# A change to a kernel

A Trainium2 kernel in raw Bass. Each change is traced through the code before it is run; then its result is given, and at the end why.

## The inputs

From the reference program:

~~~python
D_MODEL = 1024
BATCH = 1
SEQ = 512
DEPTH = 2
BLOCK = 128
A_WIDTH = D_MODEL // 2
A_HEAD_DIM = 64
A_HEADS = A_WIDTH // A_HEAD_DIM
A_KV_HEADS = A_HEADS // 4
WINDOW = 128
B_WIDTH = D_MODEL - A_WIDTH
SSM_GROUP = 16
SSM_GROUPS = B_WIDTH // SSM_GROUP
SSM_STATE = 64
DT_MIN = 0.001
DT_MAX = 0.1
C_WIDTH = D_MODEL
C_HEADS = A_HEADS
C_HEAD_DIM = C_WIDTH // C_HEADS
C_KV_HEADS = C_HEADS // 4
IDX_HEADS = 8
IDX_DIM = 64
TOPK_MAX = 256
NUM_BUCKETS = 32
REL_MAX_DIST = 1024
EPS = 1e-6
NEG_INF = -1e30
EVEN_SPLITS = (A_WIDTH, A_KV_HEADS * A_HEAD_DIM, A_KV_HEADS * A_HEAD_DIM, A_WIDTH, B_WIDTH, B_WIDTH)
ODD_SPLITS = (C_WIDTH, C_KV_HEADS * C_HEAD_DIM, C_KV_HEADS * C_HEAD_DIM, C_WIDTH,
              IDX_HEADS * IDX_DIM, IDX_DIM, IDX_HEADS)
N_EVEN = (DEPTH + 1) // 2
N_ODD = DEPTH // 2
HEAD_DIM = 64
N_HEADS_TOTAL = D_MODEL // HEAD_DIM
N_MEM_HEADS = 4
N_MIX_HEADS = N_HEADS_TOTAL - N_MEM_HEADS
D_MIX = N_MIX_HEADS * HEAD_DIM
MEM_TOKENS = 256
D_FF = 2816
def setup_inputs(seed=0):
    out = dict(first_inputs(seed))
    for name, value in second_inputs(seed + 1).items():
        if name != "x":
            out[name + "_2"] = value
    return out
def setup_inputs(seed=0):
    import zlib
    import numpy as np
    out = dict(_drawn_inputs(seed))
    spreads = {}
    factors = {'norm_g': 3.103,
     'ev_q_norm_g': 8.0,
     'ev_k_norm_g': 8.0,
     'ev_sinks': 4.864,
     'ev_ssm_log_dt': 3.827,
     'ev_ssm_a_re': 200.0,
     'ev_ssm_a_im': 3.757,
     'ev_ssm_b_re': 4.757,
     'ev_ssm_b_im': 4.728,
     'ev_ssm_c_re': 4.676,
     'ev_ssm_c_im': 4.864,
     'ev_glu_b': 8.0,
     'od_q_norm_g': 8.0,
     'od_k_norm_g': 8.0,
     'norm_mem_2': 4.65,
     'conv_b_2': 18.815,
     'norm_ffn_2': 3.645,
     'b_forget_2': 54.024}
    for name, (base, spread) in spreads.items():
        noise = np.random.default_rng([zlib.crc32(name.encode()), seed]).standard_normal(out[name].shape)
        drawn = base * np.exp(spread * noise) if base else spread * noise
        out[name] = __import__('jax').numpy.asarray(drawn.astype(out[name].dtype))
    for name, factor in factors.items():
        out[name] = (out[name] * factor).astype(out[name].dtype)
    return out
~~~

## The kernel

This version passes the check below. Parts that the changes do not touch are left out, as marked.

~~~python
import math
from contextlib import ExitStack
import numpy as np
import concourse.bass as bass
from concourse import mybir
F32 = mybir.dt.float32
F32R = mybir.dt.float32r
BF16 = mybir.dt.bfloat16
I32 = mybir.dt.int32
ALU = mybir.AluOpType
ACT = mybir.ActivationFunctionType
P = 128
S = 512
T = S // P
D = 1024
KD = D // P
# ... lines 17 to 20 left out
AH, AD, AKV = 8, 64, 2
# ... lines 22 to 24 left out
G, GH, GP = 32, 16, 64
# ... lines 26 to 32 left out
BX = 640
C_NORM_G, C_MIX, C_MEM, C_FFN, C_GLU, C_SKIP, C_EQ, C_EK, C_OQ, C_OK = 0, 16, 32, 48, 64, 72, 76, 77, 78, 79
C_CONV = 80
C_COLS = C_CONV + 2 * 176
RAW, SPLIT, SLOT, PIECE = 2, 3, 2048, 512
class Signal:
    def __init__(self, ctx, nc, name):
        self.s = ctx.enter_context(nc.semaphore(name))
        self.base = 0
    def at(self, n):
        return self.base + n
# ... lines 44 to 48 left out
    def at(self, n):
        return self.base + n
class Weights:
    def __init__(self, ctx, nc):
        self.slots = []
        self.raw = ctx.enter_context(nc.sbuf_tensor("w_raw", [P, RAW, SLOT], F32))
        self.hi = ctx.enter_context(nc.sbuf_tensor("w_hi", [P, SPLIT, SLOT], F32R))
        self.lo = ctx.enter_context(nc.sbuf_tensor("w_lo", [P, SPLIT, SLOT], F32R))
        self.loaded = [ctx.enter_context(nc.semaphore(f"w_loaded{i}")) for i in range(RAW)]
# ... lines 58 to 63 stand in the diff
        self.need = []
    def add(self, kk, nn, pieces):
        self.slots.append((kk, nn, pieces))
        r = (len(self.slots) - 1) % RAW
        self.arrived[r] += 16 * len(pieces)
        self.need.append(self.arrived[r])
    def load(self, sp, until):
        for n in range(self.sent, min(len(self.slots), until + RAW + SPLIT)):
            kk, nn, pieces = self.slots[n]
            if n >= RAW:
                sp.wait_ge(self.split_done, n - RAW + 1)
            dst = self.raw[:, n % RAW, 0:kk * nn].rearrange("p (k n) -> p k n", k=kk)
            for c, src in pieces:
                sp.dma_start(dst[:, :, c:c + src.shape[2]], src).then_inc(self.loaded[n % RAW], 16)
            self.sent = n + 1
    def split(self, pool, until):
        for n in range(self.cut, min(len(self.slots), until + SPLIT)):
            kk, nn, _ = self.slots[n]
            size = kk * nn
            raw, hi, lo = self.raw[:, n % RAW, 0:size], self.hi[:, n % SPLIT, 0:size], self.lo[:, n % SPLIT, 0:size]
# ... lines 84 to 89 stand in the diff
            pool.wait_ge(self.hi_done, n + 1)
            for c in range(0, size, PIECE):
                ins = pool.tensor_tensor(lo[:, c:min(c + PIECE, size)], raw[:, c:min(c + PIECE, size)], hi[:, c:min(c + PIECE, size)].bitcast(F32), ALU.subtract)
            ins.then_inc(self.split_done, 1)
            self.cut = n + 1
    def parts(self, n):
        kk, nn, _ = self.slots[n]
        view = lambda t: t[:, n % SPLIT, 0:kk * nn].rearrange("p (k n) -> p k n", k=kk)
        return view(self.hi), view(self.lo)
def block_kernel(nc, t, out):
    ctx = ExitStack()
    with ctx:
        sb = lambda name, shape, dt=F32: ctx.enter_context(nc.sbuf_tensor(name, shape, dt))
        sig = lambda name: Signal(ctx, nc, name)
        W = Weights(ctx, nc)
        def tiles(w, k0, kk):
            return w[k0 * P:(k0 + kk) * P, :].rearrange("(k p) n -> p k n", p=P)
        def wide(w, c0, width, kd=KD):
            first = len(W.slots)
# ... lines 109 to 111 left out
            return first
        def deep(w, k_first, k_tiles):
            first = len(W.slots)
# ... lines 115 to 118 left out
            return first
# ... lines 120 to 122 left out
        w_ev_u = [wide(ev, u0, 128), wide(ev, u0 + 128, 128), wide(ev, u0 + 256, 256)]
# ... lines 124 to 131 left out
        for half in range(2):
# ... lines 133 to 145 left out
        def deep_half(w, half, k_first, k_tiles):
            first = len(W.slots)
# ... lines 148 to 150 left out
            return first
        w_od_out = [deep_half(t["od_w_out"][0], 0, 0, KD), 0]
        w_mem_k, w_mem_v, w_q, w_k, w_v, w_qm, w_out = ([0, 0] for _ in range(7))
        HALF = FC // 2
# ... lines 155 to 159 left out
        for layer in range(2):
# ... lines 161 to 173 left out
            for part in range(2):
                first = len(W.slots)
# ... lines 176 to 182 left out
        x_hi = sb("x_hi", [P, KD, S], F32R)
        x_lo = sb("x_lo", [P, KD, S], F32R)
        col = sb("col", [P, C_COLS])
        ident = sb("ident", [P, P])
# ... lines 187 to 192 left out
        ps = ctx.enter_context(nc.psum_tensor("ps", [P, 8, 512], F32))
        bias_rows = nc.dram_tensor("bias_rows", [2, AH, BX], F32, kind="Internal")
        dve_link, act_link = sig("dve_link"), sig("act_link")
        def linker(eng, link):
            def run(ins):
                link.passed(1)
                ins.then_inc(link.s, 1)
# ... lines 200 to 203 left out
        sem = lambda name: ctx.enter_context(nc.semaphore(name))
        counts = {}
        def tally(name, total):
            s, base = counts[name] if name in counts else (sem(name), 0)
            counts[name] = (s, base + total)
            return Tally(s, base)
        out_groups = [(0, 4), (4, 4)]
        KB = 1024
        def product(pe, o, w, x, start, stop, token_major):
            for i, (a, b) in enumerate(((w[0], x[0]), (w[0], x[1]), (w[1], x[0]))):
                l, r = (b, a) if token_major else (a, b)
                mm = pe.matmul(o, l, r, start=start and i == 0, stop=stop and i == 2)
            return mm
        class Out:
# ... lines 218 to 222 left out
            def part(self, pe, half, g, tile, ks=None):
                k0, kk = self.groups[g]
                hi, lo = W.parts(self.slots[half][g])
# ... lines 226 to 237 left out
            def last_half(self, pe):
                n = len(self.groups)
                for g in range(n - 2):
                    pe.wait_ge(W.split_done, self.slots[1][g] + 1)
# ... lines 242 to 244 left out
                pe.wait_ge(W.split_done, self.slots[1][-2] + 1)
                for tile in range(2):
                    self.part(pe, 1, n - 2, tile)
                pe.wait_ge(W.split_done, self.slots[1][-1] + 1)
# ... lines 249 to 256 left out
        class Seam:
# ... lines 258 to 261 left out
            def bank(self, k):
                return ps[:, self.banks[k // 2], (k % 2) * 256:(k % 2) * 256 + 256]
            def x(self, v, k, half):
                return v[:, k, 256 * half:256 * half + 256]
            def turn(self, pe, tile):
                pe.wait_ge(self.scaled.s, self.scaled.at(tile + 1))
                for k in range(KD):
                    mm = pe.transpose(self.bank(k)[:, (tile % 2) * P:(tile % 2) * P + P], self.normed[:, tile % 2, k * P:(k + 1) * P],
                                      ident[:, :])
                    if tile % 2 == 1 and k % 2 == 1:
                        mm.then_inc(self.turned.s, 1)
            def begin(self, pe, slot, banks, half, n=P):
                hi, lo = W.parts(slot)
                for k in range(KD):
                    pe.wait_ge(self.x_ready.s, self.x_ready.at(KD * half + k + 1))
                    for j, bank in enumerate(banks):
                        mm = product(pe, ps[0:n, bank, 256 * half:256 * half + 256], [v[:, k, j * P:j * P + n] for v in (hi, lo)],
                                     [self.x(v, k, half) for v in (x_hi, x_lo)], k == 0, k == KD - 1, False)
                return mm
            def tensor(self, pe, first, banks, n=P):
# ... lines 282 to 285 left out
                self.turn(pe, 0)
                self.turn(pe, 1)
                out_.last_tile(pe, T - 1)
                self.begin_both(pe, first, banks, n)
            def begin_both(self, pe, first, banks, n=P):
                pe.wait_ge(W.split_done, first + 1)
                self.begin(pe, first, banks[0:2], 0)
                self.turn(pe, 2)
                self.turn(pe, 3)
                pe.wait_ge(W.split_done, first + 2)
                self.begin(pe, first + 1, banks[2:], 0, n)
                self.begin(pe, first, banks[0:2], 1).then_inc(W.used, 1)
                self.begin(pe, first + 1, banks[2:], 1, n).then_inc(W.used, 1)
            def preload(self, act):
                linker(act, act_link)(act.activation(seam_stat[:, 0, 0:1], eps_col[:, 0:1], ACT.Sqrt))
            def scalar(self, act):
                link = linker(act, act_link)
                normed = self.normed
                def scaled(tile):
                    act.wait_ge(self.out.added.s, self.out.added.at(4 + tile + 1))
                    if tile >= 2:
                        act.wait_ge(self.turned.s, self.turned.at(4 if tile == 3 else 1))
                    link(act.activation(normed[:, tile % 2, :], h[:, tile, :], ACT.Square, accum_out=seam_stat[:, 0, tile:tile + 1]))
                    act.activation(seam_stat[:, 1, tile:tile + 1], seam_stat[:, 0, tile:tile + 1], ACT.Sqrt, scale=1.0 / D,
                                   bias=eps_col[:, 0:1]).then_inc(self.rooted.s, 1)
                    act.wait_ge(self.inverted.s, self.inverted.at(tile + 1))
                    act.activation(normed[:, tile % 2, :], h[:, tile, :], ACT.Copy,
                                   scale=seam_stat[:, 2, tile:tile + 1]).then_inc(self.scaled.s, 1)
                def hi(half):
                    for k in range(4, KD):
                        act.wait_ge(self.turned.s, self.turned.at(4 * half + k // 2 + 1))
                        act.activation(self.x(x_hi, k, half), self.bank(k), ACT.Copy,
                                       scale=col[:, self.gain + k:self.gain + k + 1]).then_inc(self.hi_ready.s, 1)
                for tile in range(3):
                    scaled(tile)
                hi(0)
                scaled(3)
                hi(1)
            def vector(self, dve):
# ... lines 325 to 328 left out
                def low(k, half):
                    if k >= 4:
                        dve.wait_ge(self.hi_ready.s, self.hi_ready.at(4 * half + (2 if k < 6 else 4)))
                    gain = col[:, self.gain + k:self.gain + k + 1]
                    dve.scalar_tensor_tensor(self.x(x_lo, k, half), self.bank(k), gain, self.x(x_hi, k, half).bitcast(F32),
                                             ALU.mult, ALU.subtract).then_inc(self.x_ready.s, 1)
                def high_low(k, half):
                    dve.wait_ge(self.turned.s, self.turned.at(4 * half + k // 2 + 1))
                    link(dve.tensor_scalar(self.x(x_hi, k, half), self.bank(k), col[:, self.gain + k:self.gain + k + 1], None, ALU.mult))
                    low(k, half)
# ... lines 339 to 344 left out
                high_low(0, 0)
                high_low(1, 0)
                inverse(2)
                high_low(2, 0)
                high_low(3, 0)
                low(4, 0)
                low(5, 0)
                add(3)
                low(6, 0)
                low(7, 0)
                inverse(3)
                for k in range(4):
                    high_low(k, 1)
                for k in range(4, KD):
                    low(k, 1)
        class Entry(Seam):
# ... lines 361 to 393 stand in the diff
            def scalar(self, act, cols_in):
                link = linker(act, act_link)
# ... lines 396 to 402 stand in the diff
                                   bias=eps_col[:, 0:1]).then_inc(self.rooted.s, 1)
                def scaled(tile):
                    act.wait_ge(self.inverted.s, self.inverted.at(tile + 1))
# ... lines 406 to 412 stand in the diff
                squared(0)
                rooted(0)
# ... lines 415 to 427 stand in the diff
                link = linker(dve, dve_link)
                def inverse(tile):
# ... lines 430 to 444 stand in the diff
                                         accum_out=seam_stat[:, 0, 1:2]).then_inc(self.second_squared, 1)
                inverse(0)
                inverse(1)
                dve.wait_ge(self.inverted.s, self.inverted.at(2))
# ... lines 449 to 466 stand in the diff
            C = S // Q
            N = 4 * T
            def __init__(self):
                self.at = at_a
                place = at_a
                self.normed = place("a_normed", 30, [P, 2, D])
# ... lines 473 to 490 left out
                self.par, self.raw = place("s_par", 90.5, [P, 8, ST]), place("s_raw", 91.25, [P, 3, ST])
# ... lines 492 to 498 left out
                self.y_hi, self.y_lo = place("y_hi", 30, [P, 4, S], F32R), place("y_lo", 38, [P, 4, S], F32R)
                self.gb, self.val, self.gat = place("gate_b", 46, [P, 4, S]), place("glu_val", 54, [P, 4, S]), place("glu_gate", 22, [P, 4, S])
                self.window = place("window", 68, [P, AH, 2 * P])
                self.L, self.PT = place("a_L", 76, [P, 4, 2 * P]), place("a_PT", 80, [P, 2, 7 * P])
                self.stat = soft_stat
                self.bucket, self.rel = place("bucket", 0, [NB, BX]), place("rel", 2.5, [NB, AH])
# ... lines 505 to 510 stand in the diff
                    sem("a_" + n) for n in ("window_in", "h_in", "sin_asked", "sin_ready", "b_ready", "b_spread"))
                self.c_ready, self.c_spread, self.turns_ready, self.table_ready, self.last_window_in = (
                    sem("a_" + n) for n in ("c_ready", "c_spread", "turns_ready", "table_ready", "last_window_in"))
                self.v_made, self.stacked, self.v_free, self.X_ready, self.y_made, self.y_ready, self.gelu_done = (
                    sem("a_" + n) for n in ("v_made", "stacked", "v_free", "X_ready", "y_made", "y_ready", "gelu_done"))
                self.split_y, self.block_done, self.evacuated, self.squared, self.sq_summed, self.root_ready = (
                    sem("a_" + n) for n in ("split_y", "block_done", "evacuated", "squared", "sq_summed", "root_ready"))
                self.inv_ready, self.spread, self.spread_free, self.scored, self.logged, self.expd = (
                    sem("a_" + n) for n in ("inv_ready", "spread", "spread_free", "scored", "logged", "expd"))
                self.scaled, self.turned, self.copied, self.summed, self.freed, self.glu_summed = (
                    sem("a_" + n) for n in ("scaled", "turned", "copied", "summed", "freed", "glu_summed"))
                self.glu_ready, self.joined, self.ga_ready, self.half_ready = (
                    sem("a_" + n) for n in ("glu_ready", "joined", "ga_ready", "half_ready"))
                self.y_high, self.att_high, self.x_high, self.made, self.valued, self.tanh_ready, self.gate_read = (
                    sem("a_" + n) for n in ("y_high", "att_high", "x_high", "made", "valued", "tanh_ready", "gate_read"))
                self.x_in = [sem(f"a_x_in{i}") for i in range(T)]
                self.first = Entry(C_NORM_G, (0, 1, 2, 3), self.normed, self.x_in)
                b = []
                for i, (slot, j) in enumerate(((w_ev_u[0], 0), (w_ev_u[1], 0), (w_ev_u[2], 0), (w_ev_u[2], 1))):
# ... lines 530 to 536 left out
                def operand(k):
                    if k < 4:
                        return self.att_hi[:, k, :], self.att_lo[k][:, :]
                    return x_hi[:, k, :], x_lo[:, k, :]
# ... lines 541 to 546 left out
                self.gate_at = {m: s for s, parts in self.gate_fill.items() for m, k in parts if k == 4}
# ... lines 548 to 579 left out
            def load_tables(self, act):
                for dst, src, arrival in ((self.rel[:, :], "rel_bias", self.rel_in), (self.bucket[:, :], "c_bucket", self.rel_in),
                                          (self.neg[:, :, :], "c_neg_rows", self.rel_in), (ident[:, :], "c_ident", self.ident_in),
                                          (col[:, :], "l_cols", self.cols_in), (self.raw[:, :, :], "l_ssm", self.ssm_in)):
# ... lines 584 to 592 left out
            def tensor(self, pe):
                def dense(m):
# ... lines 595 to 598 left out
                    if slot == "t":
                        k, part = divmod(j, 2)
                        pe.wait_ge(self.b_spread, 8)
                        for b in range(4):
                            c0 = k * P + 32 * b
                            for power in range(4):
                                pad = self.bb if power == 0 else self.ca[:, 5 - power, :, :]
                                r = slice(96 - 32 * power, 128 - 32 * power)
                                mm = pe.matmul(ps[r, bank, b * P:(b + 1) * P], pad[:, part, c0:c0 + 32], ident[:, :], start=True, stop=True)
# ... lines 608 to 612 left out
                    if slot == "v":
                        pe.wait_ge(self.evacuated, self.unit(w_ev_v, 0) + 1)
                        for tile in range(T):
                            mm = pe.transpose(ps[:, bank, tile * P:(tile + 1) * P], self.vt[:, tile * P:(tile + 1) * P], ident[:, :])
                        mm.then_inc(self.block_done, 1)
                        return
                    if j == 0:
                        pe.wait_ge(W.split_done, slot + 1)
# ... lines 621 to 672 left out
                def spread(i):
                    if i == 0:
                        pe.wait_ge(self.inv_ready, 1)
                        pe.wait_ge(self.evacuated, self.unit("t", 7) + 1)
                    if i >= 2:
                        pe.wait_ge(self.spread_free, i - 1)
                    for tile in range(T):
                        for e in range(2):
                            c = 12 * tile + 2 * i + e
# ... lines 682 to 690 stand in the diff
                    dense(m)
                pe.wait_ge(self.sum_in, 16)
                sq_sum(0)
                sq_sum(1)
                for m in range(7, 16):
                    dense(m)
# ... lines 697 to 719 left out
            def dense_part(self, pe, m, k0, k1):
                slot, j, bank = self.units[m]
                hi, lo = W.parts(slot)
                for k in range(k0, k1):
                    mm = product(pe, ps[:, bank, :], [v[:, k, j * P:(j + 1) * P] for v in (hi, lo)], [v[:, k, :] for v in xs],
# ... lines 725 to 729 left out
            def attend(self, pe):
# ... lines 731 to 742 left out
                def turn(s):
                    _, qb = self.steps[s]
                    k0, k1 = self.keys(qb)
                    if s == 0:
                        pe.wait_ge(self.y_ready, 2)
                    if s >= 2:
                        pe.wait_ge(self.copied, s - 1)
                    for e in range(2):
                        pe.wait_ge(self.scaled, 2 * s + e + 1)
                        for i in range(k1 - k0):
                            c0 = e * (k1 - k0) * P + i * P
                            mm = pe.transpose(ps[:, 2 + 2 * (s % 2), c0:c0 + P], self.L[:, (2 * s + e) % 4, i * P:(i + 1) * P], ident[:, :])
                    mm.then_inc(self.turned, 1)
# ... lines 756 to 767 left out
                def gated(n):
                    half, i = divmod(n, 4)
                    slot = w_glu + half
                    if i == 0:
                        pe.wait_ge(W.split_done, slot + 1)
# ... lines 773 to 778 left out
                    hi, lo = W.parts(slot)
# ... lines 780 to 783 left out
                def gate_part(m, k):
                    slot, j, bank = self.units[m]
                    if k == 0 and j == 0:
                        pe.wait_ge(W.split_done, slot + 1)
# ... lines 788 to 794 left out
                for s in range(self.N):
# ... lines 796 to 806 left out
                    if s == self.N - 1:
                        pe.wait_ge(W.split_done, out_.slots[0][0] + 1)
# ... lines 809 to 816 left out
                pe.wait_ge(W.split_done, out_.slots[0][1] + 1)
# ... lines 818 to 832 left out
            def scalar(self, act):
# ... lines 834 to 905 left out
                for kv in range(2):
                    for e in range(2):
                        ins = act.activation(self.k[64 * e:64 * e + 64, kv, :], ps[64 * kv:64 * kv + 64, bank, :], ACT.Copy)
                ins.then_inc(self.evacuated, 1)
# ... lines 910 to 938 left out
            def soft(self, act):
# ... lines 940 to 949 left out
                def copy(s):
# ... lines 951 to 955 left out
                    act.wait_ge(self.turned, s + 1)
# ... lines 957 to 966 left out
                def glu(n):
# ... lines 968 to 972 left out
                    if half == 0:
                        act.activation(self.val[:, i, :], ps[:, 7 - 2 * (n % 2), :], ACT.Identity,
                                       bias=col[:, C_GLU + n:C_GLU + n + 1]).then_inc(self.glu_ready, 1)
# ... lines 976 to 987 left out
                def x_high(i):
                    act.wait_ge(self.valued, i + 1)
                    act.activation(x_hi[:, 4 + i, :], self.val[:, i, :], ACT.Copy).then_inc(self.x_high, 1)
# ... lines 991 to 1006 left out
                    if s in (1, 2):
                        y_high(2 * s - 2)
                        y_high(2 * s - 1)
                for i in range(4):
                    x_high(i)
                att_high(3)
# ... lines 1013 to 1018 stand in the diff
                    dve.wait_ge(self.rel_in, 48)
                    dve.wait_ge(self.bias_made, 1)
                    for a, root in enumerate((CD ** 0.5, AD ** 0.5)):
                        dve.scalar_tensor_tensor(self.brow[:, a, 0:512], ps[0:AH, 6, :], root, self.neg[:, a, 0:512], ALU.mult, ALU.add)
                        ins = dve.scalar_tensor_tensor(self.brow[:, a, 512:BX], ps[0:AH, 7, 0:BX - 512], root, self.neg[:, a, 512:BX],
                                                       ALU.mult, ALU.add)
                    ins.then_inc(self.brow_ready, 1)
# ... lines 1026 to 1044 left out
                self.first.vector(dve, self.cols_in, bias_tables)
                dt, a_re, a_im = (self.raw[:, i, :] for i in range(3))
# ... lines 1047 to 1059 left out
                tt(par[:, 1, :], r(10), r(11), ALU.subtract)
# ... lines 1061 to 1079 left out
                tt(r(21), r(21), r(22), ALU.subtract)
# ... lines 1081 to 1083 left out
                def times(dst, src, re, im, sign):
                    by_h = lambda x: x.unsqueeze(1).unsqueeze(3).to_broadcast([P, 2, ST, GH])
                    parts = lambda x: x.rearrange("p a (j h) -> p a j h", h=GH)
                    a, z = ps[:, 7, :].rearrange("p (a x) -> p a x", a=2), self.cm[:, :, :]
                    dve.tensor_tensor(parts(a), parts(src), by_h(re), ALU.mult)
                    link(dve.tensor_tensor(parts(z), parts(src), by_h(im), ALU.mult))
                    dve.tensor_tensor(dst[:, 0, :], a[:, 0, :], z[:, 1, :], ALU.subtract if sign > 0 else ALU.add)
                    return dve.tensor_tensor(dst[:, 1, :], a[:, 1, :], z[:, 0, :], ALU.add if sign > 0 else ALU.subtract)
# ... lines 1092 to 1101 left out
                for k in range(4):
# ... lines 1103 to 1107 left out
                    dve.tensor_tensor(w, w, ps[:, 7, :], ALU.subtract).then_inc(self.turns_ready, 1)
# ... lines 1109 to 1116 left out
                def chunk_states(k):
# ... lines 1118 to 1134 left out
                    for src, dst in ((t0, e0), (t2, e1)):
                        for b in range(4):
                            j = 4 * k + b
                            ins = dve.tensor_tensor_scan(by_j(dst)[:, b, :], par[:, 6, j:j + 1].to_broadcast([P, self.C]), by_j(src)[:, b, :],
# ... lines 1139 to 1153 left out
                def head_scale(i):
                    x = self.q[:, i, :] if i < 4 else self.k[:, i - 4, :]
                    gain = C_EQ if i < 4 else C_EK
# ... lines 1157 to 1176 left out
            def weigh(self, dve):
                link = linker(dve, dve_link)
                def logits(s):
# ... lines 1180 to 1184 left out
                    for e in range(2):
                        hd, u = 2 * pair + e, (2 * s + e) % 4
                        if s >= 2:
                            dve.wait_ge(self.turned, s - 1)
# ... lines 1189 to 1192 left out
                def scaled(s):
                    pair, qb = self.steps[s]
                    k0, k1 = self.keys(qb)
                    w = (k1 - k0) * P
                    u = 2 * s % 4
                    x = self.stat[:, u:u + 2, :]
                    dve.wait_ge(self.expd, 2 * s + 2)
                    link(dve.tensor_tensor(x[:, :, 1:2], x[:, :, 1:2], x[:, :, 3:4], ALU.add))
                    link(dve.reciprocal(x[:, :, 2:3], x[:, :, 1:2]))
                    for e in range(2):
                        dve.tensor_scalar(self.L[:, u + e, 0:w], self.L[:, u + e, 0:w], x[:, e, 2:3], None, ALU.mult).then_inc(self.scaled, 1)
# ... lines 1204 to 1208 left out
                def att_low(pair):
                    dve.wait_ge(self.att_high, pair + 1)
                    dve.tensor_tensor(self.att_lo[pair][:, :], self.ga[pair][:, :], self.att_hi[:, pair, :].bitcast(F32),
                                      ALU.subtract).then_inc(self.made, 1)
# ... lines 1213 to 1225 left out
                def x_low(i):
                    dve.wait_ge(self.x_high, i + 1)
                    dve.tensor_tensor(x_lo[:, 4 + i, :], self.val[:, i, :], x_hi[:, 4 + i, :].bitcast(F32),
                                      ALU.subtract).then_inc(self.joined, 1)
                by_time = lambda x: x.rearrange("p (c s) -> p s c", s=self.Q)
                by_step = lambda x: x.rearrange("p (s c) -> p s c", s=self.Q)
                def y_low(k):
                    dve.wait_ge(self.y_high, k + 1)
                    dve.tensor_tensor(by_time(self.y_lo[:, k, :]), by_step(self.u[:, k, :]), by_time(self.y_hi[:, k, :].bitcast(F32)),
                                      ALU.subtract).then_inc(self.split_y, 1)
                dve.wait_ge(self.sink_in, 16)
                link(dve.tensor_scalar(neg_sink[:, :], neg_sink[:, :], -1.0, None, ALU.mult))
                dve.tensor_scalar(glu_half[:, 0:4], col[:, C_GLU + 4:C_GLU + 8], 0.5, None, ALU.mult).then_inc(self.half_ready, 1)
# ... lines 1239 to 1275 left out
        def at(name, kb, shape, dt=F32):
            return at_a(name, 10 + kb, shape, dt)
        class OddLayer:
# ... lines 1279 to 1288 left out
            def __init__(self, seam, out_):
# ... lines 1290 to 1302 left out
                self.causal_in, self.far_in = sem("o_causal_in"), [sem("o_far_in0"), sem("o_far_in1")]
                self.block_done, self.evacuated, self.wi_turned, self.wi_ready = (
                    sem("o_" + n) for n in ("block_done", "evacuated", "wi_turned", "wi_ready"))
                self.dotted, self.seen_ready, self.seen_used, self.squared, self.sq_summed = (
                    sem("o_" + n) for n in ("dotted", "seen_ready", "seen_used", "squared", "sq_summed"))
                self.root_ready, self.inv_ready, self.spread, self.spread_free = (
                    sem("o_" + n) for n in ("root_ready", "inv_ready", "spread", "spread_free"))
                self.scored, self.logged, self.expd, self.scaled = (sem("o_" + n) for n in ("scored", "logged", "expd", "scaled"))
                self.turned, self.copied, self.summed, self.freed, self.made = (
                    sem("o_" + n) for n in ("turned", "copied", "summed", "freed", "made"))
                self.tanh_ready, self.gate_read = sem("o_tanh_ready"), sem("o_gate_read")
# ... lines 1314 to 1336 left out
            def scores_of(self, qb):
                first = (qb - 1) * (qb + 2) // 2
# ... lines 1339 to 1351 left out
            def tensor(self, pe):
                def dense(m, k0=0, k1=KD):
                    slot, j, bank = self.units[m]
                    if k0 == 0:
# ... lines 1356 to 1360 left out
                        if j == 0:
                            pe.wait_ge(W.split_done, slot + 1)
                    hi, lo = W.parts(slot)
# ... lines 1364 to 1433 left out
            def attend(self, pe):
# ... lines 1435 to 1447 left out
                def turn(u):
                    _, qb = self.steps[u]
                    pe.wait_ge(self.scaled, u + 1)
                    if u >= 2:
                        pe.wait_ge(self.copied, u - 1)
                    for i in range(qb + 1):
                        mm = pe.transpose(ps[:, 4 + u % 2, i * P:(i + 1) * P], self.L[:, u % 4, i * P:(i + 1) * P], ident[:, :])
                    mm.then_inc(self.turned, 1)
# ... lines 1456 to 1469 left out
                for u in range(n):
# ... lines 1471 to 1475 left out
                    if u in self.OUT:
# ... lines 1477 to 1479 left out
                        if i == 0:
                            pe.wait_ge(W.split_done, out_.slots[0][0] + 1)
# ... lines 1482 to 1490 left out
                pe.wait_ge(W.split_done, out_.slots[0][1] + 1)
# ... lines 1492 to 1497 left out
            def scalar(self, act):
# ... lines 1499 to 1512 left out
                def seen(n):
                    qb, _ = self.pairs[n]
# ... lines 1515 to 1550 left out
            def soft(self, act):
                def probs(u):
                    _, qb = self.steps[u]
# ... lines 1554 to 1557 left out
                def copy(u):
# ... lines 1559 to 1561 left out
                    act.wait_ge(self.turned, u + 1)
# ... lines 1563 to 1577 left out
            def vector(self, dve):
# ... lines 1579 to 1614 left out
                for i in range(10):
                    x, gain = self.qk[:, i, :], C_OK if i < 2 else C_OQ
# ... lines 1617 to 1620 left out
            def weigh(self, dve):
# ... lines 1622 to 1633 left out
                def scaled(u):
                    _, qb = self.steps[u]
                    w = (qb + 1) * P
                    x = self.stat[:, u % 4, :]
                    dve.wait_ge(self.expd, u + 1)
                    link(dve.reciprocal(x[:, 2:3], x[:, 1:2]))
                    dve.tensor_scalar(self.L[:, u % 4, 0:w], self.L[:, u % 4, 0:w], x[:, 2:3], None, ALU.mult).then_inc(self.scaled, 1)
# ... lines 1641 to 1658 left out
                def low(hd):
                    hi, lo = self.operand(hd)
                    dve.tensor_tensor(lo, self.gate[:, hd, :], hi.bitcast(F32), ALU.subtract).then_inc(self.made, 1)
# ... lines 1662 to 1685 left out
        HALF = FC // 2
# ... lines 1687 to 1690 left out
        normed = at("normed", 48, [P, 2, D])
        class Memory:
# ... lines 1693 to 1701 left out
            def bank(self, k):
                return ps[:, self.Y[k // 2], (k % 2) * MT:(k % 2) * MT + MT]
            def gain(self, l, k):
# ... lines 1705 to 1729 left out
            def tensor(self, pe):
# ... lines 1731 to 1736 left out
                for l in range(2):
                    for j in range(4):
# ... lines 1739 to 1745 left out
                        hi, lo = W.parts(slot)
# ... lines 1747 to 1772 left out
        class Mixer:
            SEQ = (0, 1, "m0", "m1", 2, 3, 4, 5)
            N = 8 * T
            def __init__(self, layer):
# ... lines 1777 to 1812 left out
                def turned(slot, dst, j0):
# ... lines 1814 to 1882 left out
            def dense(self, pe, m, k0, k1):
                slot, kind, j, bank, _ = self.blocks[m]
# ... lines 1885 to 1890 left out
                hi, lo = W.parts(slot)
# ... lines 1892 to 1900 left out
            def tensor(self, pe):
                layer, out_ = self.layer, self.out
                def scores(s):
# ... lines 1904 to 1924 left out
                    for b in blocks:
                        c, w = self.column(p, b), self.keys(p, b) * P
                        for e in range(2):
                            q_, k_, _ = self.head(p, e)
# ... lines 1929 to 1938 left out
                def turn(s):
                    _, p, qb = self.steps[s]
                    if s == 0:
                        pe.wait_ge(self.evacuated.s, self.evacuated.at(self.first_v + 3))
                    for e in range(2):
                        pe.wait_ge(self.scaled.s, self.scaled.at(2 * s + e + 1))
                        if s >= 1:
                            pe.wait_ge(self.copied.s, self.copied.at(2 * (s - 1) + e + 1))
                        for i in range(self.keys(p, qb)):
                            mm = pe.transpose(ps[:, 2 + e, i * P:(i + 1) * P], self.L[:, (2 * s + e) % 4, i * P:(i + 1) * P], ident[:, :])
                        mm.then_inc(self.turned.s, 1)
# ... lines 1950 to 2004 left out
            def scalar(self, act):
                link = linker(act, act_link)
                def swap(i, x):
                    if i >= 1:
                        act.wait_ge(self.swap_free, i)
                    for q in range(4):
                        ins = act.activation(ps[32 * q:32 * q + 32, 5, :], x[32 * (q ^ 1):32 * (q ^ 1) + 32, :], ACT.Copy,
# ... lines 2012 to 2032 left out
                def probs(s):
                    _, p, qb = self.steps[s]
# ... lines 2035 to 2062 left out
            def vector(self, dve):
                link, layer = linker(dve, dve_link), self.layer
                def logits(s):
                    _, p, qb = self.steps[s]
# ... lines 2067 to 2082 left out
                def scaled(s):
                    _, p, qb = self.steps[s]
                    w = self.keys(p, qb) * P
                    for e in range(2):
                        u = (2 * s + e) % 4
                        dve.wait_ge(self.expd.s, self.expd.at(2 * s + e + 1))
                        link(dve.reciprocal(self.stat[:, u, 2:3], self.stat[:, u, 1:2]))
                        dve.tensor_scalar(self.L[:, u, 0:w], self.L[:, u, 0:w], self.stat[:, u, 2:3], None, ALU.mult).then_inc(self.scaled.s, 1)
                def finish(i):
                    p = self.SEQ[i]
                    dve.wait_ge(self.summed.s, self.summed.at(2 * (i + 1)))
                    hi, lo = self.out.operand(6 + int(p[1]) if isinstance(p, str) else p)
# ... lines 2095 to 2134 left out
        class ConvFFN:
# ... lines 2136 to 2156 left out
            def up(self, pe, u):
# ... lines 2158 to 2160 left out
                hi, lo = W.parts(slot)
# ... lines 2162 to 2208 left out
            def vector(self, dve):
                link, cv = linker(dve, dve_link), self.cv
                def conv(u):
                    dve.wait_ge(self.base_ready.s, self.base_ready.at(2 * u + 2))
                    for back, j in ((1, 1), (2, 0)):
                        for half in range(2):
                            o = cv[:, u % 4, half, back:S]
                            ins = dve.scalar_tensor_tensor(o, ps[:, self.up_bank(u % HALF, half), 0:S - back], self.tap(j, half, u), o,
# ... lines 2217 to 2222 left out
                def join(u):
                    _, i = self.units[u]
# ... lines 2225 to 2302 left out
        with stage() as b:
            @b.sync
            def _(sp):
# ... lines 2306 to 2321 left out
            def _(pool):
# ... lines 2323 to 2325 left out
            def _(pe):
# ... lines 2327 to 2338 left out
            def _(act):
# ... lines 2340 to 2351 left out
            def _(dve):
# ... lines 2353 to 2422 left out
~~~

## The check

Each version is built for the chip and then run in the instruction-level simulator with its race detector on. The run must end, and the outputs must be finite and agree with the reference within bounds. A version can fail by a data race, a semaphore race, a deadlock, NaN or inf, wrong values, a read of memory that it has not written, or a refusal by the build. The simulator fills memory that was never written with NaN and refuses most reads of bytes that still belong to an earlier tile. The race detector takes semaphore waits and drains, with what follows from them, as order. Queue order serves between TensorE's matmuls and transposes, except in the row-tile case below; on another engine it does not order a compute instruction's write after an earlier compute instruction's read, whatever the distance. It also counts as data races, when nothing orders them, two engines on one PSUM bank and 32-partition quadrant, reads included; two matmuls from different row tiles of one tiling mode into one bank and quadrant; and two Pool instructions in which different Q7 cores both read or both write the same 16 partitions, the cores being counted from each operand's start partition. A wait on an engine's compute instruction covers its earlier compute instructions. Most reads of SBUF or PSUM bytes last written under another tensor's name are refused, padding included.

## Change 1, to the kernel above

~~~diff
--- before.py
+++ after.py
@@ -58,6 +58,7 @@
         self.hi_done = ctx.enter_context(nc.semaphore("w_hi_done"))
         self.split_done = ctx.enter_context(nc.semaphore("w_split_done"))
         self.used = ctx.enter_context(nc.semaphore("w_used"))
+        self.first_hi, self.first_half = ctx.enter_context(nc.semaphore("w_first_hi")), ctx.enter_context(nc.semaphore("w_first_half"))
         self.sent = 0
         self.cut = 0
         self.arrived = [0] * RAW
@@ -84,6 +85,24 @@
             pool.wait_ge(self.loaded[n % RAW], self.need[n])
             if n >= SPLIT:
                 pool.wait_ge(self.used, n - SPLIT + 1)
+            if n < 3:
+                half = size // 2
+                for c in range(0, half, PIECE):
+                    ins = pool.tensor_scalar(hi[:, c:c + PIECE], raw[:, c:c + PIECE], 1.0, 1.0, ALU.mult, ALU.mult)
+                ins.then_inc(self.first_hi, 1)
+                pool.wait_ge(self.first_hi, n + 1)
+                for c in range(0, half, PIECE):
+                    ins = pool.tensor_tensor(lo[:, c:c + PIECE], raw[:, c:c + PIECE], hi[:, c:c + PIECE].bitcast(F32), ALU.subtract)
+                ins.then_inc(self.first_half, 1)
+                for c in range(half, size, PIECE):
+                    ins = pool.tensor_scalar(hi[:, c:c + PIECE], raw[:, c:c + PIECE], 1.0, 1.0, ALU.mult, ALU.mult)
+                ins.then_inc(self.hi_done, 1)
+                pool.wait_ge(self.hi_done, n + 1)
+                for c in range(half, size, PIECE):
+                    ins = pool.tensor_tensor(lo[:, c:c + PIECE], raw[:, c:c + PIECE], hi[:, c:c + PIECE].bitcast(F32), ALU.subtract)
+                ins.then_inc(self.split_done, 1)
+                self.cut = n + 1
+                continue
             for c in range(0, size, PIECE):
                 ins = pool.tensor_scalar(hi[:, c:min(c + PIECE, size)], raw[:, c:min(c + PIECE, size)], 1.0, 1.0, ALU.mult, ALU.mult)
             ins.then_inc(self.hi_done, 1)
@@ -361,33 +380,40 @@
             def __init__(self, gain, banks, normed, arrived):
                 self.gain, self.banks, self.normed = gain, banks, normed
                 self.rooted, self.inverted, self.scaled = tally("norm_rooted", T), tally("norm_inverted", T), tally("norm_scaled", T - 1)
-                self.turned, self.hi_ready, self.x_ready = tally("norm_turned", 8), tally("norm_hi", 8), tally("norm_x", 2 * KD)
+                self.turned, self.hi_ready, self.x_ready = tally("norm_turned", 8), tally("norm_hi", 2 * KD), tally("norm_x", 2 * KD)
                 self.arrived, self.second_squared, self.second_scaled = arrived, sem("entry_squared"), sem("entry_scaled")
-            def turn(self, pe, tile):
-                if tile == 1:
+            def turn_two(self, pe, first):
+                pe.wait_ge(self.scaled.s, self.scaled.at(3 if first else 1))
+                if first == 0:
                     pe.wait_ge(self.second_scaled, 1)
-                else:
-                    pe.wait_ge(self.scaled.s, self.scaled.at(max(tile, 1)))
                 for k in range(KD):
-                    mm = pe.transpose(self.bank(k)[:, (tile % 2) * P:(tile % 2) * P + P], self.normed[:, tile % 2, k * P:(k + 1) * P],
-                                      ident[:, :])
-                    if tile % 2 == 1 and k % 2 == 1:
+                    for tile in (first, first + 1):
+                        mm = pe.transpose(self.bank(k)[:, (tile % 2) * P:(tile % 2) * P + P], self.normed[:, tile % 2, k * P:(k + 1) * P],
+                                          ident[:, :])
+                    if k % 2 == 1:
                         mm.then_inc(self.turned.s, 1)
             def tensor(self, pe, banks_free):
-                self.turn(pe, 0)
-                self.turn(pe, 1)
+                self.turn_two(pe, 0)
                 for i in range(2):
-                    pe.wait_ge(W.split_done, w_ev_u[i] + 1)
-                    self.begin(pe, w_ev_u[i], (4 + i,), 0)
-                self.turn(pe, 2)
-                self.turn(pe, 3)
+                    hi, lo = W.parts(w_ev_u[i])
+                    for k in range(KD):
+                        if k == 0:
+                            pe.wait_ge(W.first_half, w_ev_u[i] + 1)
+                        if k == KD // 2:
+                            pe.wait_ge(W.split_done, w_ev_u[i] + 1)
+                        pe.wait_ge(self.x_ready.s, self.x_ready.at(k + 1))
+                        product(pe, ps[:, 4 + i, 0:256], [v[:, k, :] for v in (hi, lo)], [self.x(v, k, 0) for v in (x_hi, x_lo)],
+                                k == 0, k == KD - 1, False)
+                self.turn_two(pe, 2)
                 for i in range(2):
                     self.begin(pe, w_ev_u[i], (4 + i,), 1).then_inc(W.used, 1)
-                pe.wait_ge(W.split_done, w_ev_u[2] + 1)
+                pe.wait_ge(W.first_half, w_ev_u[2] + 1)
                 pe.wait_ge(banks_free, 1)
                 hi, lo = W.parts(w_ev_u[2])
                 for j in range(2):
                     for k in range(KD):
+                        if j == 0 and k == KD // 2:
+                            pe.wait_ge(W.split_done, w_ev_u[2] + 1)
                         mm = product(pe, ps[:, 6 + j, :], [v[:, k, j * P:(j + 1) * P] for v in (hi, lo)], [v[:, k, :] for v in xs],
                                      k == 0, k == KD - 1, False)
                 mm.then_inc(W.used, 1)
@@ -396,7 +422,7 @@
                 def squared(tile):
                     act.wait_ge(self.arrived[tile], 16)
                     if tile >= 2:
-                        act.wait_ge(self.turned.s, self.turned.at(4 if tile == 3 else 1))
+                        act.wait_ge(self.turned.s, self.turned.at(4))
                     link(act.activation(self.normed[:, tile % 2, :], h[:, tile, :], ACT.Square, accum_out=seam_stat[:, 0, tile:tile + 1]))
                 def rooted(tile):
                     act.activation(seam_stat[:, 1, tile:tile + 1], seam_stat[:, 0, tile:tile + 1], ACT.Sqrt, scale=1.0 / D,
@@ -406,7 +432,7 @@
                     act.activation(self.normed[:, tile % 2, :], h[:, tile, :], ACT.Copy,
                                    scale=seam_stat[:, 2, tile:tile + 1]).then_inc(self.scaled.s, 1)
                 def hi(half):
-                    for k in range(4, KD):
+                    for k in range(KD):
                         act.wait_ge(self.turned.s, self.turned.at(4 * half + k // 2 + 1))
                         act.activation(self.x(x_hi, k, half), self.bank(k), ACT.Copy,
                                        scale=col[:, self.gain + k:self.gain + k + 1]).then_inc(self.hi_ready.s, 1)
@@ -415,13 +441,13 @@
                 act.wait_ge(self.second_squared, 1)
                 rooted(1)
                 scaled(0)
+                act.wait_ge(cols_in, 16)
+                hi(0)
                 squared(2)
                 rooted(2)
-                act.wait_ge(cols_in, 16)
-                hi(0)
-                scaled(2)
                 squared(3)
                 rooted(3)
+                scaled(2)
                 scaled(3)
                 hi(1)
             def vector(self, dve, cols_in, between):
@@ -430,15 +456,10 @@
                     dve.wait_ge(self.rooted.s, self.rooted.at(tile + 1))
                     dve.reciprocal(seam_stat[:, 2, tile:tile + 1], seam_stat[:, 1, tile:tile + 1]).then_inc(self.inverted.s, 1)
                 def low(k, half):
-                    if k >= 4:
-                        dve.wait_ge(self.hi_ready.s, self.hi_ready.at(4 * half + (2 if k < 6 else 4)))
+                    dve.wait_ge(self.hi_ready.s, self.hi_ready.at(KD * half + k + 1))
                     gain = col[:, self.gain + k:self.gain + k + 1]
                     dve.scalar_tensor_tensor(self.x(x_lo, k, half), self.bank(k), gain, self.x(x_hi, k, half).bitcast(F32),
                                              ALU.mult, ALU.subtract).then_inc(self.x_ready.s, 1)
-                def high_low(k, half):
-                    dve.wait_ge(self.turned.s, self.turned.at(4 * half + k // 2 + 1))
-                    link(dve.tensor_scalar(self.x(x_hi, k, half), self.bank(k), col[:, self.gain + k:self.gain + k + 1], None, ALU.mult))
-                    low(k, half)
                 dve.wait_ge(self.arrived[1], 16)
                 second = self.normed[:, 1, :]
                 dve.tensor_tensor_reduce(out=second, in0=h[:, 1, :], in1=h[:, 1, :], scale=1.0, scalar=0.0, op0=ALU.mult, op1=ALU.add,
@@ -449,18 +470,12 @@
                 dve.wait_ge(self.second_squared, 1)
                 dve.tensor_scalar(second, h[:, 1, :], seam_stat[:, 2, 1:2], None, ALU.mult).then_inc(self.second_scaled, 1)
                 dve.wait_ge(cols_in, 16)
-                high_low(0, 0)
-                high_low(1, 0)
+                for k in range(KD):
+                    low(k, 0)
                 inverse(2)
-                high_low(2, 0)
-                high_low(3, 0)
-                for k in range(4, KD):
-                    low(k, 0)
                 inverse(3)
                 between()
-                for k in range(4):
-                    high_low(k, 1)
-                for k in range(4, KD):
+                for k in range(KD):
                     low(k, 1)
         class EvenLayer:
             Q = 4
@@ -505,6 +520,7 @@
                 self.neg, self.brow = place("neg_rows", 2.75, [AH, 2, BX]), place("brow", 7.75, [AH, 2, BX])
                 self.ident_in, self.cols_in, self.ssm_in, self.bc_in, self.rel_in, self.sink_in = (
                     sem("a_" + n) for n in ("ident_in", "cols_in", "ssm_in", "bc_in", "rel_in", "sink_in"))
+                self.zero_ready = sem("a_zero_ready")
                 self.time_in, self.sum_in, self.eps_ready, self.zeroed, self.bias_made, self.brow_ready, self.rows_stored = (
                     sem("a_" + n) for n in ("time_in", "sum_in", "eps_ready", "zeroed", "bias_made", "brow_ready", "rows_stored"))
                 self.window_in, self.h_in, self.sin_asked, self.sin_ready, self.b_ready, self.b_spread = (
@@ -682,9 +698,14 @@
                             mm = pe.matmul(ps[64 * e:64 * e + 64, 2 + 4 * (i % 2), tile * P:(tile + 1) * P],
                                            self.inv[:, c:c + 1].to_broadcast([P, 64]), ident[:, :], start=True, stop=True)
                     mm.then_inc(self.spread, 1)
+                zero = x_lo[:, KD - 1, :].bitcast(F32)
+                pe.wait_ge(self.zero_ready, 1)
+                for _ in range(5):
+                    pe.matmul(ps[:, 6, :], zero[:, 0:P], zero, start=True, stop=True)
                 pe.wait_ge(self.rel_in, 48)
                 pe.matmul(ps[0:AH, 6, :], self.rel[:, :], self.bucket[:, 0:512], start=True, stop=True)
                 pe.matmul(ps[0:AH, 7, 0:BX - 512], self.rel[:, :], self.bucket[:, 512:BX], start=True, stop=True).then_inc(self.bias_made, 1)
+                pe.matmul(ps[:, 5, :], zero[:, 0:P], zero, start=True, stop=True)
                 pe.wait_ge(self.ident_in, 16)
                 self.first.tensor(pe, self.brow_ready)
                 for m in range(4, 7):
@@ -1013,6 +1034,7 @@
             def vector(self, dve):
                 link = linker(dve, dve_link)
                 R, par = self.R, self.par
+                dve.memset(x_lo[:, KD - 1, :].bitcast(F32), 0.0).then_inc(self.zero_ready, 1)
                 dve.memset(eps_col[:, :], EPS).then_inc(self.eps_ready, 1)
                 dve.memset(pih_col[:, :], math.pi / 2)
                 def bias_tables():
~~~

### Trace

1. The hunks, in order.
 - Weights: new semaphores `first_hi`, `first_half`; slots 0..2 are split in two halves on Pool (SBUF `raw`, `hi`, `lo`).
 - Entry: `hi_ready` tally 8 to 16; `turn` becomes `turn_two`; `tensor` waits on `first_half` at k=0 and `split_done` at k=4.
 - Entry.scalar: `turned` threshold, all eight `hi`, new order. Entry.vector: `high_low` is gone, `low` waits per k.
 - EvenLayer: `zero_ready`; five fp32 matmuls of zeros into bank 6 and one into bank 5; a DVE memset of `x_lo[:, 7, :]` as F32.

2. Pool split, slots 0..2. `w_ev_u` is built from widths 128, 128, 256 with kd=KD=8, so sizes are 1024, 1024, 2048 if these are the first slots; the waits `w_ev_u[i] + 1` on `first_half` need indices 0, 1, 2. The `Weights` lines before them (120 to 122) are left out, but `ev` is bound there and the diff's `n < 3` fits. Halves are 512, 512, 1024, all multiples of PIECE=512, so no slice overruns. Trip n=0: hi[0:512], `first_hi`=1, wait 1, lo[0:512], `first_half`=1, hi[512:1024], `hi_done`=1, wait 1, lo, `split_done`=1. Trip n=2: two pieces each half, counts 3. Later n=3 waits `hi_done` 4 after 3 increments: consistent. Each subtraction reads hi written by the same partitions and waits anyway. A half in flat k-major order is k 0..3, matching KD//2=4.

3. Does `first_half` cover both hi and lo of k 0..3? Its increment is on the last lo piece, and a wait on an engine's compute instruction covers its earlier compute instructions. `split_done` covers the rest. PE reads k=4 after the second wait. Closed. Pool writing hi[512:] while PE reads hi[0:512] touches different bytes.
 Two Pool instructions on different cores over the same 16 partitions: every operand starts at partition 0, so the cores match. Closed.

4. `turn_two(0)`: waits `scaled` at 1 and `second_scaled` 1. For k, tiles 0 and 1 go into `bank(k)`: `banks[k//2]`, columns (k%2)*256 + tile*128. After odd k, `turned` rises: 4 in all. `turn_two(2)` waits `scaled` at 3. Scalar's `scaled` runs for tiles 0, 2, 3: counts 1, 2, 3, and T-1=3 is the tally. Closed for counts.
 Transposes start=True clearing a bank's bits: nothing accumulates there.

5. PSUM bank conflict in the first half: PE transposes k=2,3 into bank 1 while ACT reads bank 0 after `turned` 1 (k=0,1 done). ACT `hi(0)` reads bank k//2, and DVE `low(k)` reads the same bank. Do ACT and DVE read one bank at once? DVE `low(0)` waits `hi_ready` at 1, that is, only after ACT's k=0. ACT then goes straight to k=1: `self.bank(1)` is `ps[:, banks[0], 256:512]`, the same 2 KiB bank 0. DVE `low(0,0)` reads `bank(0)` = bank 0, columns 0:256.
 Question: does anything order ACT's read k=1 against DVE's read k=0? ACT at k=1 waits only `turned.at(4*half + 0 + 1)`, already met. DVE at low(0) waits `hi_ready.at(KD*half + k + 1)` = 1, released when ACT k=0 finishes. So ACT reading `bank(1)` and DVE reading `bank(0)` overlap in time on one bank, all four quadrants. The Trainium skill's PSUM page says that two engines on one bank and quadrant collide, reads against reads included, whether or not the columns are disjoint.

6. Was this pair ordered before? The old `low` waited `4 * half + (2 if k < 6 else 4)`: for k=4,5 both ACT reads of bank 2 finished before DVE touched bank 2, and k=6,7 likewise for bank 3; k<4 was DVE alone. That rounding to the pair is what the removed line held. The new per-k wait drops it. A later wait cannot help: ACT's k=1 has no wait upon DVE at all, and DVE's low(0) needs only 1. For k=1: DVE waits 2, ACT is on bank 1 by then. So the unordered pairs are (ACT k=1, DVE k=0), (3,2), (5,4), (7,6), in both halves.

7. Could left-out lines order them? `hi`, `low`, and `x` stand in full in the diff, `bank` in the printed Seam. `Entry` uses `banks` (0,1,2,3); `banks[k // 2]` gives one bank for two k. Nothing hidden between `hi` trips. DVE may reach `low(0)` late, since it waits `cols_in` and `second_scaled`; these precede turning, so DVE is already waiting when k=0 finishes. The overlap is then real as well as unordered.

8. The remaining places. Second half: `turn_two(2)` on PE overwrites bank 0..3. It is preceded by PE waits on `x_ready` 1..8, so DVE's reads of half 0 are done, and ACT's hi reads are done before those. Ordered. ACT `squared(2)` waits `turned` at 4, so PE has finished reading normed. `rooted(2)`, `rooted(3)` come before `scaled(2)`; DVE inverse(2), inverse(3) follow low(k,0), which need `hi_ready` 8, given by `hi(0)` earlier. No cycle. `scaled(2)` overwrites normed after its own `squared(2)`: `link` raises a semaphore, and the chain `rooted`, DVE `inverted`, wait on `inverted` orders it.

9. `zero`: DVE memset writes x_lo[:, 7, :] under F32 bitcast, `zero_ready` 1, PE waits. FP32 moving operand 512 columns, 2 KiB in bank 6: legal. DVE `low(7,0)` later rewrites it; PE's last zero matmul (bank 5) needs ordering: `low` waits on `hi_ready`, then `turned`, incremented by PE after those matmuls. Ordered. Bank 5 is later started with start=True; bank 6's `rel` matmul starts with start=True on the same queue. `spread`-like earlier use of these banks does not exist yet. `between()` on DVE reads banks 6,7 after `bias_made`.

10. `between()` reading bank 6/7 while PE writes 4, 5: separate banks; PE's use of 6, 7 waits `banks_free`. Closed.

11. Weighing: counts, halves, zeros and deadlock all close. The fault is in step 5: ACT's `hi(k+1)` and DVE's `low(k)` read one PSUM bank with nothing between, certain to be unordered on each even k. The race detector counts reads on a shared bank and quadrant, so the forecast is a data race in the entry's first half, at bank 0.

Verdict before the run: it fails with a data race (chance of passing: 5 in 100).

### Result

The version failed with a data race.

~~~text
PsumBankConflict: PSUM bank conflict (core 0): DVE READ(ps) and the earlier Activation READ(ps) both use PSUM bank 0, partitions 0-31, and nothing orders them: the earlier instruction is Activation instruction #13 and engine DVE is only synchronized with Activation instructions through #12.
Prior Instruction I-11968 : ACT Activation wait:S[norm_turned]>=1 out=[dt.float32r@x_hi_set+512:[[4096, 128], [1, 256]]] in=[dt.float32@ps_set+256:[[4096, 128], [1, 256]], 0, dt.float32@col_set+1:[[432, 128], [1, 1]], 0] func=ActivationFunctionType.Copy  update:S[norm_hi]++1
Current Instruction I-13899 : DVE TensorScalarPtr wait:S[norm_hi]>=1 out=[dt.float32r@x_lo_set:[[4096, 128], [1, 256]]] in=[dt.float32@ps_set:[[4096, 128], [1, 256]], dt.float32@col_set:[[432, 128], [1, 1]], dt.float32@x_hi_set:[[4096, 128], [1, 256]]] op0=AluOpType.mult reverse0=False op1=AluOpType.subtract reverse1=False apply_transpose=False is_tensor_scalar_addr=False is_scalar_tensor_tensor=True is_tensor_tensor_scan=False negate_second_output=False  update:S[norm_x]++1
~~~

## Trying a fix

Step 5 found this fault: I-11968 is `hi(0)` at k=1, reading PSUM bank 0 at offset 256, and I-13899 is `low(0, 0)`, released by `norm_hi` >= 1, Activation #12 rather than #13. `low` must wait for both reads of its bank, in both halves.

~~~diff
--- before.py
+++ after.py
@@ -457,5 +457,5 @@
                     dve.reciprocal(seam_stat[:, 2, tile:tile + 1], seam_stat[:, 1, tile:tile + 1]).then_inc(self.inverted.s, 1)
                 def low(k, half):
-                    dve.wait_ge(self.hi_ready.s, self.hi_ready.at(KD * half + k + 1))
+                    dve.wait_ge(self.hi_ready.s, self.hi_ready.at(KD * half + 2 * (k // 2) + 2))
                     gain = col[:, self.gain + k:self.gain + k + 1]
                     dve.scalar_tensor_tensor(self.x(x_lo, k, half), self.bank(k), gain, self.x(x_hi, k, half).bitcast(F32),
~~~

The thresholds become 2, 2, 4, 4, 6, 6, 8, 8, plus 8 in the second half, so ACT has left a bank before DVE reads it. The largest, 16, equals the tally, and `hi` never waits for `low` within a half, so no cycle arises. PE refills the banks only after `x_ready` 8. What remains is a second fault behind the first, likely in left-out lines: the slot order or the early use of banks 5 and 6. Chance of passing: 85 in 100.

The patched version passed the check.

The run confirms that with pair thresholds no conflict is left and that no second fault hid behind the first; the patched version was not run on a chip. The patch cures the fault with a real order. It gives up the DVE's `low` of an even k overlapping ACT's `hi` of the next k, and keeps the rest of the change. No other printed place needs mending: `Seam`'s `low` already waits by pairs. The hunks were tested only together.

## Why change 1 failed

The case turns on the rule, in the Trainium skill's PSUM page and in the stated check, that two engines on one bank and quadrant need an order, reads included. Before the change, `high_low` kept k below 4 on the DVE alone, and the pair rounding in `low` protected the rest.

The page measured ScalarE read with VectorE read raising the error on trn2 and mostly returning wrong data, so on a chip the run could end with that error and wrong values when the reads overlap (not run for this kernel).

The trace in hindsight. The forecast was right. Step 5 decided it, and step 6 named the removed pair rounding. Step 7 has slips that leave the verdict untouched. The method `x` stands in the printed `Seam`, not in the diff. The DVE does not wait for `second_scaled` but raises it, and `cols_in` does not precede the turning, since `turn_two(0)` has no wait on it. Step 7's conclusion still stands: ACT's `hi(0)` waits for `cols_in` and for the turning, the turning waits for the DVE's raise of `second_scaled`, and after that raise the DVE has only `cols_in` to wait for before `low(0, 0)`. The race needs only the missing order.

Step 9's "`spread`-like earlier use of these banks does not exist yet" rests on left-out lines. Step 2 assumed, with an "if", that the weight slots start at 0, while lines before `w_ev_u` are left out.

Step 8's "It is preceded by PE waits on `x_ready` 1..8" holds: the loop waits `self.x_ready.at(k + 1)` for k 0 to 7 before `turn_two(2)`.

Step 6's four pairs recount correctly; the message confirms only the first. The pass of the patched version, with one line changed, settles for the simulator the doubts over the halved split and the zero matmuls.

To carry over. When a wait between two engines that read or write PSUM is made finer, check which bank and quadrant each index maps to: where two indices share one, every access of the one engine there must be ordered, before or after, against every access of the other.
